# A change to a kernel

A Trainium2 kernel in raw Bass. Each change is traced through the code before it is run; then its result is given, and at the end why.

## The inputs

From the reference program:

~~~python
D_MODEL = 1024
BATCH = 1
SEQ = 256
DEPTH = 2
HEAD_DIM = 64
CHUNK = 64
Q_BLOCK = 128
N_HEADS_A = 8
N_HEADS_B = 8
N_HEADS_C = 8
N_HEADS_D = 8
N_KV_D = 2
LEFT_CHUNKS_C = 8
REL_CLIP = 128
WINDOW_D = 128
WINDOW_CHUNKS_D = WINDOW_D // CHUNK
D_FF = 2816
D_PLE = 256
EPS = 1e-6
NEG = -1e30
A_W = N_HEADS_A * HEAD_DIM
B_W = N_HEADS_B * HEAD_DIM
C_W = N_HEADS_C * HEAD_DIM
D_W = N_HEADS_D * HEAD_DIM
KV_W = N_KV_D * HEAD_DIM
MIX_EVEN = A_W + B_W
MIX_ODD = C_W + D_W
IN_EVEN = 3 * A_W + N_HEADS_A + 3 * B_W
IN_ODD = 3 * C_W + D_W + 2 * KV_W
kernel_name = 'hybrid_streaming_fox_sb_chunk_swa'
_drawn_inputs = setup_inputs
def setup_inputs(seed: int = 0) -> dict:
    key = jax.random.key(seed)
    ks = jax.random.split(key, 24)
    f32 = jnp.float32
    ne = (DEPTH + 1) // 2
    no = DEPTH // 2
    def w(k, shape, fan_in):
        return jax.random.normal(k, shape, f32) * fan_in ** -0.5
    def gain(k, shape):
        return 1.0 + 0.01 * jax.random.normal(k, shape, f32)
    return {
        'x': jax.random.normal(ks[0], (BATCH, SEQ, D_MODEL), f32),
        'p': jax.random.normal(ks[1], (DEPTH, BATCH, SEQ, D_PLE), f32),
        'ln_ffn1': gain(ks[2], (DEPTH, D_MODEL)),
        'w_ffn1_gu': w(ks[3], (DEPTH, D_MODEL, 2 * D_FF), D_MODEL),
        'w_ffn1_down': w(ks[4], (DEPTH, D_FF, D_MODEL), D_FF),
        'ln_mix': gain(ks[5], (DEPTH, D_MODEL)),
        'w_in_even': w(ks[6], (ne, D_MODEL, IN_EVEN), D_MODEL),
        'b_forget': 1.0 + 5.0 * jax.random.uniform(ks[7], (ne, N_HEADS_A), f32),
        'w_out_even': w(ks[8], (ne, MIX_EVEN, D_MODEL), MIX_EVEN),
        'w_in_odd': w(ks[9], (no, D_MODEL, IN_ODD), D_MODEL),
        'rel_bias': 0.1 * jax.random.normal(ks[10], (no, N_HEADS_C, 2 * REL_CLIP + 1), f32),
        'sinks': 0.5 * jax.random.normal(ks[11], (no, N_HEADS_D), f32),
        'w_out_odd': w(ks[12], (no, MIX_ODD, D_MODEL), MIX_ODD),
        'ln_ffn2': gain(ks[13], (DEPTH, D_MODEL)),
        'w_ffn2_gu': w(ks[14], (DEPTH, D_MODEL, 2 * D_FF), D_MODEL),
        'w_ffn2_down': w(ks[15], (DEPTH, D_FF, D_MODEL), D_FF),
        'ln_ple': gain(ks[16], (DEPTH, D_MODEL)),
        'w_ple_gate': w(ks[17], (DEPTH, D_MODEL, D_MODEL), D_MODEL),
        'w_ple_proj': w(ks[18], (DEPTH, D_PLE, D_MODEL), D_PLE),
        'ln_final': gain(ks[19], (D_MODEL,)),
    }
def setup_inputs(seed=0):
    import zlib
    import numpy as np
    out = dict(_drawn_inputs(seed))
    spreads = {}
    factors = {'ln_ffn1': 8.0,
     'ln_mix': 8.0,
     'rel_bias': 31.774,
     'sinks': 7.806,
     'ln_ffn2': 8.0,
     'ln_ple': 64.0,
     'ln_final': 32.215}
    for name, (base, spread) in spreads.items():
        noise = np.random.default_rng([zlib.crc32(name.encode()), seed]).standard_normal(out[name].shape)
        drawn = base * np.exp(spread * noise) if base else spread * noise
        out[name] = __import__('jax').numpy.asarray(drawn.astype(out[name].dtype))
    for name, factor in factors.items():
        out[name] = (out[name] * factor).astype(out[name].dtype)
    return out
~~~

## The kernel

This version passes the check below. Parts that the changes do not touch are left out, as marked.

~~~python
from contextlib import ExitStack
import concourse.bass as bass
from concourse import mybir
ALU = mybir.AluOpType
ACT = mybir.ActivationFunctionType
AX_X = mybir.AxisListType.X
F32 = mybir.dt.float32
F32R = mybir.dt.float32r
BF16 = mybir.dt.bfloat16
I32 = mybir.dt.int32
P = 128
D_MODEL, SEQ, D_FF, D_PLE, DEPTH = 1024, 256, 2816, 256, 2
HD = 64
HEADS = 8
GROUP_W = HEADS * HD
CHUNK = 64
REL_CLIP = 128
KD = D_MODEL // P
KF = D_FF // P
KPLE = D_PLE // P
TOK = SEQ // P
EPS = 1e-6
BIG = 1e30
RING = 4
CH = KD * 256
# ... lines 26 to 29 left out
SCALE = HD ** -0.5
class Phase:
    def __init__(self, kind, layer, which, c0, chunks, units):
        self.kind, self.layer, self.which, self.c0, self.chunks = kind, layer, which, c0, chunks
# ... lines 34 to 37 left out
        for kind, which, chunks, unit in (
            ("gu", 0, 2 * KF // 2, CH // 2), ("down", 0, 2 * KD, CH_DOWN // 2),
            ("in", 0, 12 if layer == 0 else 9, CH // 2), ("out", 0, 4, CH // 2),
            ("gu", 1, 2 * KF // 2, CH // 2), ("down", 1, 2 * KD, CH_DOWN // 2),
            ("proj", 0, 1, CH // 2), ("gate", 0, 4, CH // 2),
        ):
# ... lines 44 to 51 left out
        scale = -SCALE if neg else SCALE
# ... lines 53 to 75 left out
X_BANK = 2
# ... lines 77 to 80 left out
    for ph in phases:
# ... lines 82 to 103 left out
def trunk(nc, x, p, ln_ffn1, w_ffn1_gu, w_ffn1_down, ln_mix, w_in_even, b_forget, w_out_even, w_in_odd,
# ... lines 105 to 108 left out
    for ph in phases:
# ... lines 110 to 116 left out
    with ExitStack() as ctx:
        def sb(name, shape, dt):
            return ctx.enter_context(nc.sbuf_tensor(name, shape, dt))
        def sem(name):
            return ctx.enter_context(nc.semaphore(name))
        xT = sb("xT", [P, KD, SEQ], F32)
        xsA = sb("xsA", [P, KD, 2, SEQ], F32R)
        raw = sb("raw", [P, RING, CH], F32)
        wsp = sb("wsp", [P, RING, 2, CH], F32R)
        with ExitStack() as region:
            osp = region.enter_context(nc.sbuf_tensor("osp", [P, KD, 2, SEQ], F32R))
            qT = region.enter_context(nc.sbuf_tensor("qT", [P, 8, SEQ], F32))
            kT = region.enter_context(nc.sbuf_tensor("kT", [P, 8, SEQ], F32))
# ... lines 130 to 132 left out
        with ExitStack() as region:
            xin = region.enter_context(nc.sbuf_tensor("xin", [P, TOK, D_MODEL], F32))
            gin = region.enter_context(nc.sbuf_tensor("gin", [P, P], F32))
            proj = region.enter_context(nc.sbuf_tensor("proj", [P, KD, SEQ], F32))
            yT = region.enter_context(nc.sbuf_tensor("yT", [P, KD, SEQ], F32))
            yN = region.enter_context(nc.sbuf_tensor("yN", [P, TOK, D_MODEL], F32))
            rel_sb = region.enter_context(nc.sbuf_tensor("rel_sb", [HEADS, 3 * P], F32))
# ... lines 140 to 142 left out
        with ExitStack() as region:
            pin = region.enter_context(nc.sbuf_tensor("pin", [P, TOK, D_PLE], F32))
            gain_rows = region.enter_context(nc.sbuf_tensor("gain_rows", [P, D_MODEL], F32))
            region.enter_context(nc.sbuf_tensor("pin_pad", [P, 6 * 2 * SEQ - TOK * D_PLE - D_MODEL], F32))
            psp = region.enter_context(nc.sbuf_tensor("psp", [P, KPLE, 2, SEQ], F32R))
# ... lines 148 to 155 left out
        ident = sb("ident", [P, P], F32)
        cumtri = sb("cumtri", [P, 2 * P], F32)
        negtri = sb("negtri", [P, P], F32)
        negones = sb("negones", [P, P], F32)
        gains = sb("gains", [P, (4 * DEPTH + 1) * KD], F32)
# ... lines 161 to 167 left out
        ssum = sb("ssum", [P, 2], F32)
        rstd = sb("rstd", [P, SEQ], F32)
        rdiag = sb("rdiag", [P, TOK, P], F32)
# ... lines 171 to 175 left out
        rfin = sb("rfin", [P, TOK], F32)
        wf_raw = sb("wf_raw", [P, KD, HEADS], F32)
        wf = sb("wf", [P, 2, KD, HEADS], F32R)
        bf = sb("bf", [P, HEADS], F32)
        nsink = sb("nsink", [P, HEADS], F32)
        fl = sb("fl", [P, TOK, HEADS], F32)
        fa = sb("fa", [P, TOK, HEADS], F32)
        logf = sb("logf", [P, TOK, HEADS], F32)
        fcum = sb("fcum", [P, TOK, HEADS], F32)
        negmax = sb("negmax", [P, 2, 2], F32)
        rowsum = sb("rowsum", [P, 4, 2], F32)
        rinv = sb("rinv", [P, 4, 2], F32)
        ps = ctx.enter_context(nc.psum_tensor("ps", [P, 8, 512], F32))
        BANK_S, BANK_PT, BANK_F = 4, 6, 7
        BANK_O = (3, 7)
        BANK_COL, BANK_ROW = 7, 6
        landed = [sem(f"landed{s}") for s in range(RING)]
        hi = sem("hi")
# ... lines 194 to 201 stand in the diff
        gains_t, gains_ready = sem("gains_t"), sem("gains_ready")
        gu_cross, gu_sum, gu_norm = sem("gu_cross"), sem("gu_sum"), sem("gu_norm")
        gu_silu, gu_prod, gu_hi, gu_lo = sem("gu_silu"), sem("gu_prod"), sem("gu_hi"), sem("gu_lo")
        resid, xs_hi, xs_lo = sem("resid"), sem("xs_hi"), sem("xs_lo")
        sq_ready, sq_added = sem("sq_ready"), sem("sq_added")
        col_done, row_done = sem("col_done"), sem("row_done")
        nstep, rcol_ready, rdiag_ready, rstd_ready = sem("nstep"), sem("rcol_ready"), sem("rdiag_ready"), sem("rstd_ready")
        qk_ready, v_ready = sem("qk_ready"), sem("v_ready")
        f_biased = sem("f_biased")
        wf_hi, wf_lo, fl_done, f_step, f_act = sem("wf_hi"), sem("wf_lo"), sem("fl_done"), sem("f_step"), sem("f_act")
        half_resid, tile_half = sem("half_resid"), sem("tile_half")
        fcum_done, fk_done, bias_ready = sem("fcum_done"), sem("fk_done"), sem("bias_ready")
        chunk_bias, chunk_mask = sem("chunk_bias"), sem("chunk_mask")
        sink_set = sem("sink_set")
        k_swapped = sem("k_swapped")
        scores_done, logits_ready = sem("scores_done"), sem("logits_ready")
        exp_done, pt_done, pt_ready = sem("exp_done"), sem("pt_done"), sem("pt_ready")
        sb_abs, sb_e, sb_log, sb_sp, incl_done, sb_a = sem("sb_abs"), sem("sb_e"), sem("sb_log"), sem("sb_sp"), sem("incl_done"), sem("sb_a")
        norm_step, probs_ready, pv_done = sem("norm_step"), sem("probs_ready"), sem("pv_done")
        os_hi, os_lo = sem("os_hi"), sem("os_lo")
        p_t, p_hi, p_lo = sem("p_t"), sem("p_hi"), sem("p_lo")
        proj_ready, g_norm, g_sig, g_prod = sem("proj_ready"), sem("g_norm"), sem("g_sig"), sem("g_prod")
        in_gain, x_natural, row_gate, row_prod, row_sum = sem("in_gain"), sem("x_natural"), sem("row_gate"), sem("row_prod"), sem("row_sum")
        row_squared, row_scaled, rfin_ready = sem("row_squared"), sem("row_scaled"), sem("rfin_ready")
        y_low, y_high, stored = sem("y_low"), sem("y_high"), sem("stored")
# ... lines 227 to 233 stand in the diff
            col = (norm % 4) * DEPTH * KD + (norm // 4) * KD + m if norm < 4 * DEPTH else 4 * DEPTH * KD + m
            return gains[:, col:col + 1]
        def stream(norm):
            return xsB if norm == 4 else xsA
        heads = [(layer, group, h) for layer in range(DEPTH) for group in range(2) for h in range(HEADS)]
        is_sb = [layer == 0 and group == 1 for layer, group, h in heads]
        soft_no = [sum(not s for s in is_sb[:g]) for g in range(len(heads))]
        stick_no = [sum(is_sb[:g]) for g in range(len(heads))]
        def head_q(g):
            _, group, h = heads[g]
            r = HD * (h % 2)
            return slice(r, r + HD), 4 * group + h // 2
# ... lines 246 to 250 left out
        def keys_of(t):
            return slice(0, P) if t == 0 else slice(P, LOGITS)
        def prob_cols(t, sink=0):
            first, n = ((0, P), (P + 1, 2 * P))[t]
# ... lines 255 to 285 left out
        def weight_source(ph, r):
            i = ph.layer
            if ph.kind == "gu":
                w = (w_ffn1_gu, w_ffn2_gu)[ph.which]
                pair, up = r
                return w[i].rearrange("(k p) n -> p k n", p=P)[:, :, bass.ds(pair * 256 + up * D_FF, 256)]
            if ph.kind == "down":
                w = (w_ffn1_down, w_ffn2_down)[ph.which]
                m, half = r
                return w[i].rearrange("(k p) n -> p k n", p=P)[:, half * (KF // 2):(half + 1) * (KF // 2), bass.ds(m * P, P)]
            if ph.kind == "in":
                w = (w_in_even, w_in_odd)[i]
                if i == 1 and r >= 6:
                    r = (8, 6, 7)[r - 6]
                col = r * 256 + (HEADS if i == 0 and r >= 6 else 0)
                return w[0].rearrange("(k p) n -> p k n", p=P)[:, :, col:col + 256]
            if ph.kind == "out":
                w = (w_out_even, w_out_odd)[i]
                return w[0].rearrange("(k p) n -> p k n", p=P)[:, :, r * 256:(r + 1) * 256]
            if ph.kind == "gate":
                return w_ple_gate[i].rearrange("(k p) n -> p k n", p=P)[:, :, r * 256:(r + 1) * 256]
            return w_ple_proj[i].rearrange("(k p) n -> p k n", p=P)
        block = ctx.enter_context(nc.Block())
        @block.sync
        def _(sp):
            def load(ph, r, c, lap=0):
                if not (isinstance(lap, int) and c < RING):
                    sp.wait_ge(lo, 2 * (c - RING) + 2 + 2 * RING * lap)
# ... lines 314 to 333 stand in the diff
                    for r in range(ph.chunks - 2, ph.chunks):
                        load(ph, (r // 2, r % 2), c0 + r)
                elif ph.kind == "down":
                    with sp.Fori(0, ph.chunks // RING) as i:
                        for r in range(RING):
                            load(ph, (2 * i + r // 2, r % 2), c0 + r, lap=i)
                else:
                    for r in range(ph.chunks):
                        load(ph, r, c0 + r)
            out_rows = out[0].rearrange("(t p) d -> p t d", p=P)
            for t in range(TOK):
                sp.wait_ge(y_high, t + 1)
                sp.dma_start(out_rows[:, t, D_MODEL // 2:], yN[:, t, D_MODEL // 2:]).then_inc(stored, 16)
            sp.wait_ge(stored, 2 * 16 * TOK)
        @block.gpsimd
        def _(pool):
            made = [0]
            def const(ins):
                made[0] += 1
                ins.then_inc(consts, 1)
            def settle():
                pool.wait_ge(consts, made[0])
# ... lines 356 to 414 left out
        def _(act):
            ptr = [0]
            def split_unit(u, ph, lap=0):
                c, half = u // 2, u % 2
# ... lines 419 to 421 left out
                if half == 0 and not (u == 0 and isinstance(lap, int)) or u == 1 and isinstance(lap, int):
                    act.wait_ge(landed[s], 16 * (c // RING + 1) + 16 * lap)
                if half == 0:
                    if c >= RING:
                        act.wait_ge(tile_done, tile_end[c - RING] + 2 * RING * lap)
                act.activation(wsp[:, s, 0, half * n:(half + 1) * n], raw[:, s, half * n:(half + 1) * n],
                               ACT.Copy).then_inc(hi, 1)
            def phase_of(u):
                return [ph for ph in phases if ph.c0 <= u // 2][-1]
            def advance(to):
                while ptr[0] < min(to, 2 * n_chunks):
                    split_unit(ptr[0], phase_of(ptr[0]))
                    ptr[0] += 1
            state = {"T": 0}
            def hidden_step(F, T, b, f, units):
                act.wait_ge(tile_done, T)
                act.activation(cross[:], ps[:, b:b + 3:2, SEQ:], ACT.Copy).then_inc(gu_cross, 1)
# ... lines 439 to 443 left out
                act.activation(hff[:, f, 0, :], hidden[:], ACT.Copy).then_inc(gu_hi, 1)
            def gate_up(ph):
                F0, c0, T0 = ph.F0, ph.c0, state["T"]
# ... lines 447 to 457 left out
                with act.Fori(0, laps) as i:
                    for j in range(RING):
                        f = 2 + j
                        units = tuple((lambda q=ptr[0] + 2 * j + h: split_unit(q, ph, lap=i)) for h in range(2))
                        hidden_step(F0 + f + RING * i, T0 + 4 * (f // 2) + f % 2 + 3 + 2 * RING * i, gu_bank(f),
                                    RING * i + f, units)
                ptr[0] += 2 * RING * laps
# ... lines 465 to 467 left out
            def next_tile():
                state["T"] += 1
                act.wait_ge(tile_done, state["T"])
            def new_stream(norm, m):
                R = KD * norm + m
                act.wait_ge(resid, R + 1)
                act.activation(stream(norm)[:, m, 0, :], xT[:, m], ACT.Copy, scale=gain(norm, m)).then_inc(xs_hi, 1)
                if R >= KD + 2:
                    act.wait_ge(sq_added, R - KD - 1)
                act.activation(sq[:, R % 2], xT[:, m], ACT.Square).then_inc(sq_ready, 1)
            nc.scalar.preload_act_table_set("silu_and_others")
            for n, g in enumerate((ln_ffn1, ln_mix, ln_ffn2, ln_ple)):
# ... lines 480 to 512 stand in the diff
                    new_stream(norm, m)
                    if m < KD - 1:
                        advance(2 * (ph.c0 + 2 * m + 6))
            def mixer_in(ph, norm):
                if ph.layer == 1:
                    act.wait_ge(tile_done, state["T"])
                    src = bass.AP(rel_scratch, 0, [[1, P], [3 * P, HEADS], [1, 257]])
                    act.dma_start(hankel[:], src).then_inc(rel_back, 16)
                for n, (chunk, col, what, idx, scale) in enumerate(IN_TILES[ph.layer]):
                    next_tile()
                    if is_v(what):
                        if what == "v":
                            group, j, t = idx
                            start, w = GROUP_W * group + 256 * j, 256
                        else:
                            t, start, w = idx, GROUP_W, P
                        act.wait_ge(rcol_ready, norm + 1)
                        act.activation(vN[:, t, start:start + w], ps[:, in_bank(n), 0:w], ACT.Copy,
                                       scale=rcol[:, t:t + 1]).then_inc(v_ready, 1)
# ... lines 532 to 537 left out
                    if ph.layer == 1 and n == 3:
                        act.wait_ge(rel_back, 16)
                        for col, far in ((0, P), (P, 2 * P), (2 * P, P)):
                            act.activation(bias[:, :, col:col + P], hankel[:, :, far:far - P:-1], ACT.Copy,
                                           scale=-1.0).then_inc(chunk_bias, 1)
                    if ph.layer == 0 and n == 0:
                        nc.scalar.preload_act_table_set("natural_log_exp_and_others")
                        act.wait_ge(f_step, 2)
                        act.activation(fa[:], fa[:], ACT.Exp, scale=-1.0).then_inc(f_act, 1)
# ... lines 547 to 551 left out
            def weights_of(g):
# ... lines 553 to 555 left out
                for t in range(TOK):
                    act.wait_ge(logits_ready, 2 * b + t + 1)
                    row = probs[:, s, prob_cols(t, swa)]
                    act.activation(row, row, ACT.Exp, bias=negmax[:, s, t:t + 1], scale=-1.0,
                                   accum_out=rowsum[:, g % 4, t:t + 1]).then_inc(exp_done, 1)
            def attention_step(layer, i):
                first, n = 2 * HEADS * layer, 2 * HEADS
                g = first + i
                if 3 <= i and i % 2 == 1:
                    pair = (g - 3) // 2
                    act.wait_ge(pv_done, 2 * pair + 2)
                    act.activation(osp[:, pair % KD, 0, :], ps[:, BANK_O[pair % 2], 0:SEQ], ACT.Copy).then_inc(os_hi, 1)
# ... lines 568 to 672 left out
        def _(dve):
# ... lines 674 to 682 left out
            def advance(to):
                while ptr[0] < min(to, 2 * n_chunks):
                    split_unit(ptr[0], phase_of(ptr[0]))
                    ptr[0] += 1
# ... lines 687 to 702 left out
            def gate_up(ph):
                F0, T0 = ph.F0, state["T"]
# ... lines 705 to 723 left out
            def next_tile():
                state["T"] += 1
                dve.wait_ge(tile_done, state["T"])
            def low_part(norm, m):
                R = KD * norm + m
                dve.wait_ge(xs_hi, R + 1)
                xs = stream(norm)
                dve.wait_ge(resid, R + 1)
                dve.scalar_tensor_tensor(xs[:, m, 1, :], xT[:, m], gain(norm, m), xs[:, m, 0, :].bitcast(F32),
                                         ALU.mult, ALU.subtract).then_inc(xs_lo, 1)
            def inverse_root(norm):
# ... lines 735 to 740 left out
                else:
                    dve.wait_ge(sq_nat, TOK)
                sums = ps[:, BANK_COL, 0:TOK] if norm else ssum[:]
                step(dve.tensor_scalar(var[:], sums, 1.0 / D_MODEL, EPS, ALU.mult, ALU.add))
                dve.tensor_scalar(nhalf[:], var[:], -0.5, None, ALU.mult).then_inc(nstep, 1)
                state["n"] += 1
                step(dve.tensor_scalar(rcol[:].bitcast(I32), var[:].bitcast(I32), 1, None, ALU.logical_shift_right))
                step(dve.tensor_scalar(rcol[:].bitcast(I32), rcol[:].bitcast(I32), -1.0, float(MAGIC), ALU.mult, ALU.add))
                def square_term(t):
                    y = rcol[:, t:t + 1]
                    return dve.tensor_scalar(rtmp[:, t:t + 1], y, y, nhalf[:, t:t + 1], ALU.mult, ALU.mult)
                def corrected(t):
                    y = rcol[:, t:t + 1]
                    return dve.tensor_scalar(y, rtmp[:, t:t + 1], 1.5, y, ALU.add, ALU.mult)
                for turn in range(3):
                    square_term(0)
                    step(square_term(1))
                    corrected(0)
                    last = corrected(1)
                    if turn < 2:
                        step(last)
                last.then_inc(rcol_ready, 1)
                dve.wait_ge(rcol_ready, norm + 1)
                if norm == 7:
# ... lines 765 to 790 stand in the diff
            dve.tensor_scalar(nsink[:], nsink[:], -1.0, None, ALU.mult).then_inc(f_step, 1)
            dve.wait_ge(wf_hi, 1)
            dve.tensor_tensor(wf[:, 1], wf_raw[:], wf[:, 0].bitcast(F32), ALU.subtract).then_inc(wf_lo, 1)
            def down(ph, norm):
                dve.wait_ge(resid, KD)
                for m in range(KD):
                    next_tile()
                    dve.scalar_tensor_tensor(tile_s[:], ps[:, m % 2, 0:SEQ], 0.5, xT[:, m], ALU.mult, ALU.add).then_inc(tile_half, 1)
                    state["h"] += 1
                    dve.wait_ge(tile_half, state["h"])
                    dve.scalar_tensor_tensor(xT[:, m], ps[:, m % 2, SEQ:], 0.5, tile_s[:], ALU.mult, ALU.add).then_inc(resid, 1)
                    if m < KD - 1:
                        advance(ptr[0] + 1)
                    low_part(norm, m)
                    if m < KD - 1:
                        advance(2 * (ph.c0 + 2 * m + 6))
            def forget_gate():
                fp = ps[:, BANK_F, 0:TOK * 2 * HEADS].rearrange("p (t s h) -> p t s h", t=TOK, s=2)
                dve.wait_ge(fl_done, 1)
                for t in range(TOK):
                    last = dve.scalar_tensor_tensor(fl[:, t], fp[:, t, 0], rcol[:, t:t + 1], bf[:], ALU.mult, ALU.add)
                last.then_inc(f_biased, 1)
                dve.wait_ge(f_biased, 1)
                for t in range(TOK):
                    last = dve.scalar_tensor_tensor(fl[:, t], fp[:, t, 1], rcol[:, t:t + 1], fl[:, t], ALU.mult, ALU.add)
# ... lines 816 to 819 left out
                dve.scalar_tensor_tensor(logf[:], fl[:], 0.0, fa[:], ALU.min, ALU.subtract).then_inc(f_step, 1)
            def mixer_in(ph, norm):
                for n, (chunk, col, what, idx, scale) in enumerate(IN_TILES[ph.layer]):
# ... lines 823 to 826 left out
                    if not is_v(what):
                        dst = (qT if what == "q" else kT)[:, idx, :]
                        if ph.layer == 1 and what == "q" and idx >= 4:
                            dve.wait_ge(dist_done, N_DIST)
                            scale = swa_scale[:, idx - 4:idx - 3]
                        dve.scalar_tensor_tensor(dst, ps[:, bank, 0:SEQ], scale, rstd[:], ALU.mult, ALU.mult).then_inc(qk_ready, 1)
# ... lines 833 to 836 left out
                    if ph.layer == 0 and n == 3:
                        dve.wait_ge(fcum_done, 1)
                        dve.tensor_copy(fcum[:], ps[:, BANK_F, 0:TOK * HEADS].rearrange("p (t h) -> p t h", t=TOK)).then_inc(f_step, 1)
# ... lines 840 to 857 left out
            def logits(g):
                layer, _, h = heads[g]
# ... lines 860 to 1023 left out
        def _(pe):
            reader = {}
            def reuse(bank):
                if bank in reader:
                    pe.wait_ge(*reader[bank])
# ... lines 1029 to 1036 left out
            def wide_product(bank, weights, moving, first, last, ready=None):
                whi, wlo = weights
                if ready is not None:
                    pe.wait_ge(*ready)
                pe.matmul(ps[:, bank, :], whi, moving.rearrange("p s t -> p (s t)"), start=first, stop=False)
                return pe.matmul(ps[:, bank, SEQ:], wlo, moving[:, 0, :], start=False, stop=last)
            def chunk_w(slot, k, col, width=256):
                base = k * width + col
                return wsp[:, slot, 0, base:base + P], wsp[:, slot, 1, base:base + P]
            def tile8(bank, slot, col, xs, xs_base=None, sem_=None, form=product, halves=None, mid=None):
                for k in range(KD):
                    if mid is not None and k == KD // 2:
                        mid()
                    if halves is not None and k % (KD // 2) == 0:
                        pe.wait_ge(lo, 2 * halves + 1 + k // (KD // 2))
                    ready = (sem_, xs_base + k + 1) if xs_base is not None else None
                    mm = form(bank, chunk_w(slot, k, col), xs[:, k], k == 0, k == KD - 1, ready)
                mm.then_inc(tile_done, 1)
                return mm
            def column_sums(norm):
                pe.wait_ge(sq_added, KD * norm)
                if norm in (2, 6):
                    pe.wait_ge(os_lo, KD * (1 + norm // 6))
                for t in range(TOK):
                    mm = pe.matmul(ps[:, BANK_COL, t:t + 1], sqsum[:, t * P:(t + 1) * P], cumtri[:, 2 * P - 1:2 * P],
                                   start=True, stop=True)
                mm.then_inc(col_done, 1)
            def spread_rows(norm):
                if norm == 2 or norm == 6:
# ... lines 1066 to 1078 stand in the diff
                        for n in range(2):
                            if ks[0] == 0:
                                reuse(n)
                            for k in ks:
                                ready = (xs_lo, KD * norm + k + 1) if n == 0 else None
                                mm = wide_product(n, chunk_w(c0 % RING, k, n * P), xs[:, k], k == 0, k == KD - 1, ready)
# ... lines 1085 to 1100 stand in the diff
                pe.wait_ge(rstd_ready, norm + 1)
# ... lines 1102 to 1115 stand in the diff
                half = KF // 2
                R0 = KD * (norm + 1)
                def row_tile(m, lap=0):
                    bank = m % 2
                    for part in range(2):
                        c = ph.c0 + 2 * m + part
                        chunk_ready(c, lap)
                        for k in range(half):
                            f = part * half + k
                            ready = (gu_lo, ph.F0 + f + 1) if m == 0 else None
                            mm = wide_product(bank, chunk_w(c % RING, k, 0, P), hff[:, f], f == 0, f == KF - 1, ready)
                    mm.then_inc(tile_done, 1)
                for m in range(2):
                    reuse(m)
                    row_tile(m)
                with pe.Fori(0, KD // 2 - 1) as i:
                    for m in (2, 3):
                        pe.wait_ge(resid, R0 + m - 1 + 2 * i)
# ... lines 1134 to 1136 left out
            def token_tile(out_, t, xs, weights):
                for k in range(KD):
# ... lines 1139 to 1142 left out
                    mm = pe.matmul(out_, xlo, w[:, 0], start=False, stop=k == KD - 1)
                return mm
            def forget_logits(xs):
                pe.wait_ge(wf_lo, 1)
                for t in range(TOK):
                    out_ = ps[:, BANK_F, 2 * HEADS * t:2 * HEADS * (t + 1)]
                    for k in range(KD):
                        mm = pe.matmul(out_, xs[:, k, 0, t * P:(t + 1) * P], wf[:, :, k, :], start=k == 0, stop=True,
                                       skip_group_check=k > 0)
                        mm = pe.matmul(out_[:, 0:HEADS], xs[:, k, 1, t * P:(t + 1) * P], wf[:, 0, k, :], start=False,
                                       stop=True, skip_group_check=True)
                mm.then_inc(fl_done, 1)
# ... lines 1155 to 1167 left out
            def mixer_in(ph, norm):
                xs = stream(norm)
# ... lines 1170 to 1289 left out
            def out_half(ph, m, half, norm):
# ... lines 1291 to 1293 left out
                for k in range(KD // 2):
                    f = KD // 2 * half + k
                    ready = (os_lo, KD * ph.layer + f + 1) if m == 0 else None
                    mm = product(bank, chunk_w(c % RING, f, (m % 2) * P), osp[:, f], k == 0, k == KD // 2 - 1, ready)
                mm.then_inc(tile_done, 1)
                reader[bank] = (half_resid, KD * ph.layer + m + 1) if half == 0 else (resid, KD * (norm + 1) + m + 1)
            def mixer_out(ph, norm):
# ... lines 1301 to 1305 left out
                for m in range(KD):
                    out_half(ph, m, 1, norm)
                    if m == 5:
                        pe.wait_ge(in_p, 16 * (ph.layer + 1))
                        for k in range(KPLE):
                            for t in range(TOK):
                                mm = pe.transpose(ps[:, 5, k * SEQ + t * P:k * SEQ + (t + 1) * P], pin[:, t, k * P:(k + 1) * P], ident[:])
                        mm.then_inc(p_t, 1)
            def ple(ph_proj, ph_gate, norm):
                for kind, m in PLE_TILES:
# ... lines 1316 to 1319 left out
                    if kind == "p":
                        if m == 0:
                            pe.wait_ge(p_lo, ph_proj.layer + 1)
                        for k in range(KPLE):
                            mm = product(bank, chunk_w(c % RING, k, m * P, D_MODEL), psp[:, k], k == 0, k == KPLE - 1)
                        mm.then_inc(tile_done, 1)
# ... lines 1326 to 1332 left out
            def ple_rows(ph_proj, ph_gate, norm):
                xs, c = stream(norm), ph_proj.c0
                pe.wait_ge(p_lo, ph_proj.layer + 1)
                chunk_ready(c)
                for i, (t, half) in enumerate(PROJ_ROWS):
# ... lines 1338 to 1340 left out
                    for k in range(KPLE):
                        first = k * D_MODEL + half * D_MODEL // 2
# ... lines 1343 to 1346 left out
                        mm = pe.matmul(out_, plo, whi, start=False, stop=k == KPLE - 1)
                    mm.then_inc(tile_done, 1)
                    reader[bank] = (proj_ready, KD * ph_proj.layer + 2 * i + 2)
                    if i == 2:
                        column_sums(norm)
                pe.wait_ge(resid, KD * (norm + 1))
                for t in range(TOK):
                    for m in range(KD):
                        mm = pe.transpose(ps[:, X_BANK + 2 * t + m // 4, (m % 4) * P:(m % 4 + 1) * P], xT[:, m, t * P:(t + 1) * P], ident[:])
                mm.then_inc(x_natural, 1)
                pe.wait_ge(xs_lo, KD * (norm + 1))
                for i, (t, r) in enumerate(GATE_ROWS):
                    bank, c = ROW_BANKS[(i + 1) % 3], ph_gate.c0 + r
                    chunk_ready(c)
                    reuse(bank)
                    view = wsp[:, c % RING, :, 0:KD * 256].rearrange("p s (k n) -> p s k n", k=KD)
# ... lines 1363 to 1387 stand in the diff
                if ph.kind == "gu":
                    gate_up(ph, norm)
                elif ph.kind == "down":
                    down(ph, norm)
                    norm += 1
                elif ph.kind == "in":
                    mixer_in(ph, norm)
                elif ph.kind == "out":
                    mixer_out(ph, norm)
                    norm += 1
                elif ph.kind == "proj" and ph.layer == DEPTH - 1:
# ... lines 1399 to 1402 left out
_INS = ['x', 'p', 'ln_ffn1', 'w_ffn1_gu', 'w_ffn1_down', 'ln_mix', 'w_in_even', 'b_forget', 'w_out_even', 'w_in_odd',
        'rel_bias', 'sinks', 'w_out_odd', 'ln_ffn2', 'w_ffn2_gu', 'w_ffn2_down', 'ln_ple', 'w_ple_gate', 'w_ple_proj',
# ... lines 1405 to 1420 left out
~~~

## The check

Each version is built for the chip and then run in the instruction-level simulator with its race detector on. The run must end, and the outputs must be finite and agree with the reference within bounds. A version can fail by a data race, a semaphore race, a deadlock, NaN or inf, wrong values, a read of memory that it has not written, or a refusal by the build. The simulator fills memory that was never written with NaN and refuses most reads of bytes that still belong to an earlier tile.

## Change 1, to the kernel above

~~~diff
--- before.py
+++ after.py
@@ -194,8 +194,9 @@
         lo = sem("lo")
         tile_done = sem("tile_done")
         in_g, in_p, in_small = sem("in_g"), sem("in_p"), sem("in_small")
-        in_x = [sem(f"in_x{t}") for t in range(TOK)]
+        in_x = [sem(f"in_x{b}") for b in range(2)]
         in_g0, in_w0, x_turned, sq_nat = sem("in_g0"), sem("in_w0"), sem("x_turned"), sem("sq_nat")
+        quarter_hi, quarter_lo = sem("quarter_hi"), sem("quarter_lo")
         in_rel, rel_out, rel_back, rel_ext = sem("in_rel"), sem("rel_out"), sem("rel_back"), sem("rel_ext")
         consts = sem("consts")
         dist_abs, dist_done = sem("dist_abs"), sem("dist_done")
@@ -227,7 +228,14 @@
         N_CONSTS, N_IDENT = 18, 2
         N_DIST = 4 + HEADS
         GU_START = 2
-        WARM, WARM_2 = 12, 16
+        WARM_GAINS, WARM_X, WARM_REST = 8, 2, 2
+        X_BANK_0 = 4
+        COPY_ORDER = (3, 0, 1, 2)
+        def row_bank(norm):
+            return 7 if norm == 0 else BANK_ROW
+        def quarter(q):
+            first = CH // 2 + q * CH // 4
+            return slice(first, first + CH // 4)
         def gu_bank(f):
             return 4 * (f // 2 % 2) + f % 2
         def gain(norm, m):
@@ -314,20 +322,26 @@
                 k, n = (KF // 2, P) if ph.kind == "down" else (KPLE, D_MODEL) if ph.kind == "proj" else (KD, 256)
                 dst = raw[:, c % RING, 0:k * n].rearrange("p (k n) -> p k n", k=k)
                 if isinstance(lap, int) and c == 0:
-                    sp.dma_start(dst[:, 0:k // 2], weight_source(ph, r)[:, 0:k // 2]).then_inc(in_w0, 16)
-                    sp.dma_start(dst[:, k // 2:], weight_source(ph, r)[:, k // 2:]).then_inc(landed[0], 16)
-                    sp.wait_ge(consts, N_CONSTS)
-                    sp.dma_start(rel_sb[:, 0:2 * REL_CLIP + 1], rel_bias[0]).then_inc(in_rel, 16)
+                    half = k // 2
+                    sp.dma_start(dst[:, 0:half], weight_source(ph, r)[:, 0:half]).then_inc(in_w0, 16)
+                    for b in range(2):
+                        cols = slice(b * D_MODEL // 2, (b + 1) * D_MODEL // 2)
+                        sp.dma_start(xin[:, :, cols], x_rows[:, :, cols]).then_inc(in_x[b], 16)
+                    sp.dma_start(dst[:, half:], weight_source(ph, r)[:, half:]).then_inc(landed[0], 16)
                 else:
                     sp.dma_start(dst, weight_source(ph, r)).then_inc(landed[c % RING], 16)
             x_rows = x[0].rearrange("(t p) d -> p t d", p=P)
-            for t in range(TOK):
-                sp.dma_start(xin[:, t, :], x_rows[:, t, :]).then_inc(in_x[t], 16)
             for ph in phases:
                 c0 = ph.c0
                 if ph.kind == "gu":
                     for r in range(RING):
                         load(ph, (r // 2, r % 2), c0 + r)
+                    if c0 == 0:
+                        sp.dma_start(wf_raw[:], w_in_even[0].rearrange("(k p) n -> p k n", p=P)[:, :, 3 * GROUP_W:3 * GROUP_W + HEADS]).then_inc(in_small, 16)
+                        sp.dma_start(bf[:], b_forget.broadcast_to([P, HEADS])).then_inc(in_small, 16)
+                        sp.dma_start(nsink[:], sinks.broadcast_to([P, HEADS])).then_inc(in_small, 16)
+                        sp.wait_ge(consts, N_CONSTS)
+                        sp.dma_start(rel_sb[:, 0:2 * REL_CLIP + 1], rel_bias[0]).then_inc(in_rel, 16)
                     with sp.Fori(0, (ph.chunks - RING - 2) // RING) as i:
                         for r in range(RING):
                             load(ph, (2 * i + (r + RING) // 2, r % 2), c0 + RING + r, lap=i)
@@ -480,33 +494,34 @@
                 rows = DEPTH * KD
                 act.dma_start(gin[n * rows:(n + 1) * rows, :], g.rearrange("l (k p) -> (l k) p", p=P)).then_inc(in_g if n else in_g0, 16)
             act.dma_start(gin[4 * DEPTH * KD:(4 * DEPTH + 1) * KD, :], ln_final.rearrange("(k p) -> k p", p=P)).then_inc(in_g, 16)
-            act.dma_start(wf_raw[:], w_in_even[0].rearrange("(k p) n -> p k n", p=P)[:, :, 3 * GROUP_W:3 * GROUP_W + HEADS]).then_inc(in_small, 16)
-            act.dma_start(bf[:], b_forget.broadcast_to([P, HEADS])).then_inc(in_small, 16)
-            act.dma_start(nsink[:], sinks.broadcast_to([P, HEADS])).then_inc(in_small, 16)
-            for t in range(TOK):
-                act.wait_ge(in_x[t], 16)
-                act.activation(yN[:, t, :], xin[:, t, :], ACT.Square, accum_out=ssum[:, t:t + 1]).then_inc(sq_nat, 1)
             def first_copies(b):
                 act.wait_ge(xs_lo, 2 * b + 2)
-                act.activation(xT[:, 2 * b:2 * b + 2, :], ps[:, 2 + b, :].rearrange("p (m t) -> p m t", m=2), ACT.Copy).then_inc(resid, 2)
+                act.activation(xT[:, 2 * b:2 * b + 2, :], ps[:, X_BANK_0 + b, :].rearrange("p (m t) -> p m t", m=2), ACT.Copy).then_inc(resid, 2)
+            advance(1)
             act.wait_ge(gains_ready, 1)
-            for b in range(4):
-                act.wait_ge(x_turned, b + 1)
-                for m in (2 * b, 2 * b + 1):
-                    act.activation(xsA[:, m, 0, :], ps[:, 2 + b, (m % 2) * SEQ:(m % 2 + 1) * SEQ], ACT.Copy,
-                                   scale=gain(0, m)).then_inc(xs_hi, 1)
-                advance(min(b + 1, 2))
-            advance(4)
-            first_copies(0)
-            first_copies(1)
+            for m in range(KD):
+                act.wait_ge(x_turned, m // 2 + 1)
+                act.activation(xsA[:, m, 0, :], ps[:, X_BANK_0 + m // 2, (m % 2) * SEQ:(m % 2 + 1) * SEQ], ACT.Copy,
+                               scale=gain(0, m)).then_inc(xs_hi, 1)
+                if m == 4:
+                    act.wait_ge(landed[0], 16)
+                    act.activation(wsp[:, 0, 0, quarter(0)], raw[:, 0, quarter(0)], ACT.Copy).then_inc(quarter_hi, 1)
+                if m == 5:
+                    act.activation(wsp[:, 0, 0, quarter(1)], raw[:, 0, quarter(1)], ACT.Copy).then_inc(hi, 1)
+                    ptr[0] += 1
+            advance(6)
+            first_copies(COPY_ORDER[0])
+            first_copies(COPY_ORDER[1])
+            for t in range(TOK):
+                act.activation(yN[:, t, :], xin[:, t, :], ACT.Square, accum_out=ssum[:, t:t + 1]).then_inc(sq_nat, 1)
+            advance(7)
+            first_copies(COPY_ORDER[2])
+            advance(8)
+            first_copies(COPY_ORDER[3])
             act.wait_ge(in_small, 48)
             act.activation(wf[:, 0], wf_raw[:], ACT.Copy).then_inc(wf_hi, 1)
-            advance(6)
-            first_copies(2)
-            first_copies(3)
             act.wait_ge(rel_ext, 1)
             act.dma_start(rel_scratch.ap(), rel_sb[:]).then_inc(rel_out, 16)
-            advance(2 * RING)
             def down(ph, norm):
                 for m in range(KD):
                     state["T"] += 1
@@ -765,26 +780,36 @@
                     return
                 for t in range(TOK):
                     dve.tensor_scalar(rdiag[:, t], ident[:], rcol[:, t:t + 1], None, ALU.mult).then_inc(rdiag_ready, 1)
+                if norm == 0:
+                    advance(7)
                 dve.wait_ge(row_done, norm + 1)
-                dve.tensor_scalar(rstd[:], ps[:, BANK_ROW, 0:SEQ], -1.0, None, ALU.mult).then_inc(rstd_ready, 1)
+                dve.tensor_scalar(rstd[:], ps[:, row_bank(norm), 0:SEQ], -1.0, None, ALU.mult).then_inc(rstd_ready, 1)
                 dve.wait_ge(rstd_ready, norm + 1)
             dve.memset(rtmp[:], 0.0).then_inc(gu_sum, GU_START)
             dve.wait_ge(gains_t, 1)
-            dve.tensor_copy(gains[:, 0:DEPTH * KD], ps[:, 6, 0:DEPTH * KD]).then_inc(gains_ready, 1)
+            dve.tensor_copy(gains[:, 0:DEPTH * KD], ps[:, 2, 0:DEPTH * KD]).then_inc(gains_ready, 1)
+            advance(1)
             dve.wait_ge(gains_ready, 1)
-            for b in range(4):
-                dve.wait_ge(xs_hi, 2 * b + 2)
-                for m in (2 * b, 2 * b + 1):
-                    dve.scalar_tensor_tensor(xsA[:, m, 1, :], ps[:, 2 + b, (m % 2) * SEQ:(m % 2 + 1) * SEQ], gain(0, m),
-                                             xsA[:, m, 0, :].bitcast(F32), ALU.mult, ALU.subtract).then_inc(xs_lo, 1)
-                advance(min(b + 1, 2))
+            for m in range(KD):
+                dve.wait_ge(xs_hi, m + 1)
+                dve.scalar_tensor_tensor(xsA[:, m, 1, :], ps[:, X_BANK_0 + m // 2, (m % 2) * SEQ:(m % 2 + 1) * SEQ], gain(0, m),
+                                         xsA[:, m, 0, :].bitcast(F32), ALU.mult, ALU.subtract).then_inc(xs_lo, 1)
+                if m == 4:
+                    dve.wait_ge(quarter_hi, 1)
+                    dve.tensor_tensor(wsp[:, 0, 1, quarter(0)], raw[:, 0, quarter(0)], wsp[:, 0, 0, quarter(0)].bitcast(F32),
+                                      ALU.subtract).then_inc(quarter_lo, 1)
+                if m == 5:
+                    dve.wait_ge(hi, 2)
+                    dve.tensor_tensor(wsp[:, 0, 1, quarter(1)], raw[:, 0, quarter(1)], wsp[:, 0, 0, quarter(1)].bitcast(F32),
+                                      ALU.subtract).then_inc(lo, 1)
+                    ptr[0] += 1
             dve.wait_ge(gains_t, 2)
-            dve.tensor_copy(gains[:, DEPTH * KD:], ps[:, 7, DEPTH * KD:(4 * DEPTH + 1) * KD]).then_inc(gains_ready, 1)
-            advance(4)
+            dve.tensor_copy(gains[:, DEPTH * KD:], ps[:, 3, DEPTH * KD:(4 * DEPTH + 1) * KD]).then_inc(gains_ready, 1)
+            advance(6)
             inverse_root(0)
+            advance(8)
             dve.wait_ge(in_rel, 16)
             dve.tensor_copy(rel_sb[:, 257:], rel_sb[:, 256:257].broadcast_to([HEADS, 3 * P - 257])).then_inc(rel_ext, 1)
-            advance(6)
             dve.wait_ge(consts, N_CONSTS)
             dve.tensor_scalar(dist_swa[:].bitcast(I32), dist_swa[:].bitcast(I32), NO_SIGN, None, ALU.bitwise_and).then_inc(dist_abs, 1)
             dve.wait_ge(in_small, 48)
@@ -1066,13 +1091,36 @@
                     pe.wait_ge(pt_ready, soft_no[-1] + 1 if norm == 6 else HEADS)
                 for t in range(TOK):
                     pe.wait_ge(rdiag_ready, 2 * norm + t + 1)
-                    mm = pe.matmul(ps[:, BANK_ROW, t * P:(t + 1) * P], negones[:], rdiag[:, t], start=True, stop=True)
+                    mm = pe.matmul(ps[:, row_bank(norm), t * P:(t + 1) * P], negones[:], rdiag[:, t], start=True, stop=True)
                 mm.then_inc(row_done, 1)
             def chunk_ready(c, lap=0):
                 pe.wait_ge(lo, 2 * c + 2 + 2 * RING * lap)
+            def first_tiles(ph, xs):
+                for k in range(KD):
+                    if k % 4 == 0:
+                        pe.wait_ge(lo, 1 + k // 4) if k < 4 else pe.wait_ge(quarter_lo, 1)
+                    if k == 6:
+                        pe.wait_ge(lo, 2)
+                    for n in range(2):
+                        mm = wide_product(n, chunk_w(0, k, n * P), xs[:, k], k == 0, k == KD - 1, (xs_lo, k + 1) if n == 0 else None)
+                        if k == KD - 1:
+                            mm.then_inc(tile_done, 1)
+                for r in range(1, RING):
+                    for n in range(2):
+                        bank = 4 * (r // 2) + 2 * (r % 2) + n
+                        reuse(bank)
+                        if bank == 7:
+                            pe.wait_ge(rstd_ready, 1)
+                        turn = r == 2 and n == 1
+                        if turn:
+                            pe.wait_ge(resid, 2)
+                        tile8(bank, r, n * P, xs, form=wide_product, halves=r if n == 0 else None,
+                              mid=(lambda: spread_rows(0)) if turn else None)
             def gate_up(ph, norm):
                 c0, F0 = ph.c0, ph.F0
                 xs = stream(norm)
+                if norm == 0:
+                    first_tiles(ph, xs)
                 if norm == 4:
                     chunk_ready(c0)
                     for ks in (range(KD - 2), range(KD - 2, KD)):
@@ -1085,16 +1133,14 @@
                             if k == KD - 1:
                                 mm.then_inc(tile_done, 1)
                     column_sums(norm)
-                for r in range(norm == 4, 2):
-                    if norm or r:
-                        chunk_ready(c0 + r)
+                for r in range(norm == 4, 2 if norm else 0):
+                    chunk_ready(c0 + r)
                     for n in range(2):
                         bank = 2 * r + n
                         reuse(bank)
                         tile8(bank, (c0 + r) % RING, n * P, xs, KD * norm if (r, n) == (0, 0) else None, xs_lo,
-                              form=wide_product, halves=c0 if norm == 0 and (r, n) == (0, 0) else None,
-                              mid=lambda: spread_rows(norm) if norm == 4 and n else None)
-                        if (r, n) == (0, 0) and norm:
+                              form=wide_product, mid=lambda: spread_rows(norm) if norm == 4 and n else None)
+                        if (r, n) == (0, 0):
                             column_sums(norm)
                         if (r, n) == (1, 0) and norm != 4:
                             spread_rows(norm)
@@ -1102,14 +1148,19 @@
                 pe.wait_ge(resid, KD)
                 if ph.which == 1:
                     pe.wait_ge(p_lo, ph.layer + 1)
-                with pe.Fori(0, (ph.chunks - 2) // RING) as i:
+                def chunk_tiles(r, lap):
+                    c, pair = c0 + 2 + r, 1 + r // 2
+                    chunk_ready(c, lap)
+                    for n in range(2):
+                        if r % 2 == 0:
+                            pe.wait_ge(gu_sum, F0 + 2 * (pair - 2) + n + 1 + GU_START + RING * lap)
+                        tile8(gu_bank(2 * pair) + 2 * (r % 2) + n, c % RING, n * P, xs, form=wide_product)
+                if norm == 0:
+                    for r in range(2, RING):
+                        chunk_tiles(r, 0)
+                with pe.Fori(1 if norm == 0 else 0, (ph.chunks - 2) // RING) as i:
                     for r in range(RING):
-                        c, pair = c0 + 2 + r, 1 + r // 2
-                        chunk_ready(c, lap=i)
-                        for n in range(2):
-                            if r % 2 == 0:
-                                pe.wait_ge(gu_sum, F0 + 2 * (pair - 2) + n + 1 + GU_START + RING * i)
-                            tile8(gu_bank(2 * pair) + 2 * (r % 2) + n, c % RING, n * P, xs, form=wide_product)
+                        chunk_tiles(r, i)
                 for b in range(4):
                     reader[b] = (gu_sum, F0 + KF - 1 + b % 2 + GU_START)
             def down(ph, norm):
@@ -1363,25 +1414,31 @@
                     token_tile(ps[:, bank, 0:SEQ], t, xs, lambda k: view[:, :, k, :]).then_inc(tile_done, 1)
                     reader[bank] = (row_gate, i + 1)
             pe.wait_ge(consts, N_IDENT)
-            for _ in range(WARM):
-                pe.matmul(ps[:, 0, 0:P], ident[:], ident[:], start=True, stop=True)
+            def warm(n):
+                for _ in range(n):
+                    pe.matmul(ps[:, 0, 0:P], ident[:], ident[:], start=True, stop=True)
+            warm(WARM_GAINS)
             first = DEPTH * KD
             pe.wait_ge(in_g0, 16)
-            pe.transpose(ps[:, 6, 0:first], gin[0:first, :], ident[0:first, 0:first]).then_inc(gains_t, 1)
-            for t in range(TOK):
-                pe.wait_ge(in_x[t], 16)
-                for m in range(KD):
-                    col = (m % 2) * SEQ + t * P
-                    mm = pe.transpose(ps[:, 2 + m // 2, col:col + P], xin[:, t, m * P:(m + 1) * P], ident[:])
-                    if t == TOK - 1 and m % 2 == 1:
+            pe.transpose(ps[:, 2, 0:first], gin[0:first, :], ident[0:first, 0:first]).then_inc(gains_t, 1)
+            warm(WARM_X)
+            for b in range(2):
+                pe.wait_ge(in_x[b], 16)
+                for m in range(4 * b, 4 * b + 4):
+                    for t in range(TOK):
+                        col = (m % 2) * SEQ + t * P
+                        mm = pe.transpose(ps[:, X_BANK_0 + m // 2, col:col + P], xin[:, t, m * P:(m + 1) * P], ident[:])
+                    if m % 2 == 1:
                         mm.then_inc(x_turned, 1)
+                if b == 0:
+                    warm(WARM_REST)
             pe.wait_ge(in_g, 16 * 4)
             G = (4 * DEPTH + 1) * KD
-            pe.transpose(ps[:, 7, 0:G], gin[0:G, :], ident[0:G, 0:G]).then_inc(gains_t, 1)
-            for _ in range(WARM_2):
-                pe.matmul(ps[:, 0, 0:P], ident[:], ident[:], start=True, stop=True)
-            for b in range(4):
-                reader[2 + b] = (resid, 2 * b + 2)
+            pe.transpose(ps[:, 3, 0:G], gin[0:G, :], ident[0:G, 0:G]).then_inc(gains_t, 1)
+            for b in range(2):
+                reader[2 + b] = (gains_ready, b + 1)
+            for n, b in enumerate(COPY_ORDER):
+                reader[X_BANK_0 + b] = (resid, 2 * n + 2)
             pe.wait_ge(consts, N_CONSTS)
             norm = 0
             for n, ph in enumerate(phases):
~~~

### Trace

1. Hunks in order.
   - Semaphores: `in_x` is now per column half; `quarter_hi` and `quarter_lo` are new.
   - Constants: x goes to banks 4..7 (`X_BANK_0 = 4`), `COPY_ORDER` is (3,0,1,2), and `row_bank(0)` is 7.
   - Sync: the x loads sit between the two halves of chunk 0; the `in_small` loads and `rel_sb` come after chunks 1..3.
   - Scalar: new start order, half 1 of chunk 0 in quarters, squares later.
   - Vector: the low parts wait per m; `advance(7)` sits inside `inverse_root(0)`.
   - Tensor: `first_tiles` and `chunk_tiles`, Fori from 1; gains in banks 2 and 3.

2. Are the x loads safe? `xin[:, :, cols]` with b=0 takes columns 0..511 and b=1 takes 512..1023, each with its own semaphore. PE waits `in_x[b]` and transposes m=4b..4b+3, that is columns 512b..512b+511. The Scalar squares no longer wait on `in_x`. They come after `x_turned` 4, which PE signals after both waits, so that read of `xin` is ordered.

3. Moved small loads: three DMAs give `in_small` 48, and both readers wait for 48. `rel_sb` still follows `sp.wait_ge(consts, N_CONSTS)`. `gin` needs `in_g` 64, and four DMAs give that.

4. Quarters: CH = 2048, so `quarter(0)` is 1024..1535 (k=4,5) and `quarter(1)` is 1536..2047 (k=6,7). Unit 0 makes hi 1 and lo 1; quarter 1 makes hi 2 and lo 2. Vector waits `quarter_hi` 1, then hi 2. PE waits lo 1 at k=0, `quarter_lo` 1 at k=4 and lo 2 at k=6. The reload of slot 0 waits lo 2, which comes from the later Vector instruction; the Trainium skill gives Vector as strict FIFO, so quarter 0 is behind it as well. `ptr` becomes 2 on both engines.

5. PE banks: chunk 0 goes to banks 0,1; r=1 to 2,3; r=2 to 4,5; r=3 to 6,7. These equal `gu_bank(0..3)` with its +2 for up. Readers of banks 2,3 are `gains_ready` 1,2. Copies run in bank order 7,4,5,6 with resid 2,4,6,8, matching `reader[X_BANK_0 + b]`. Bank 7 carries the row sums after resid 2, and tile (3,1) waits `rstd_ready` 1 before overwriting it. The `start` flags in step with k act on different banks.

6. Could the start hang? Scalar: six units, copies of banks 7 and 4, squares, unit 6, copy 5, unit 7, copy 6. Vector: six units, `sq_nat` 2, rdiag, unit 6, then `row_done` 1. PE at r=2, n=1 needs resid 6, which needs only unit 6 on Scalar; its mid point needs `rdiag_ready` 2, issued before Vector's row wait. At r=3, n=0 PE needs lo 7, then lo 8. Unit 7 on Vector follows `inverse_root(0)`, whose row sum PE already issued. There is no cycle.

7. Tile counts: `first_tiles` gives 8, `chunk_tiles` r=2,3 give 4, four laps of 8 give 32: 44 as before. Lap 0, r=2 is chunk 4: `chunk_ready` needs lo 10, and bank 0 waits `gu_sum` 3. The first Fori trip, i=1, r=0 is chunk 6 (c=2, lap 1): lo 6+8 = 14. The last, i=4, r=3 is chunk 21: 12+32 = 44. All correct.

8. Vector enters gate_up with `ptr` 8 where it was 6; the lines of its gate_up are left out. Scalar enters at 8 in both versions. Nothing printed shows a dependence on 6.

9. Does the finer wait in the low parts keep engines off one bank? Before, Vector waited `xs_hi, 2 * b + 2`, so Scalar had finished both reads of bank 2+b. Now it is `dve.wait_ge(xs_hi, m + 1)`, with reads of `ps[:, X_BANK_0 + m // 2, ...]`.
   - m=0: Scalar reads bank 4, columns 0..255, and raises xs_hi to 1. Scalar goes on to m=1, `x_turned` 1 being already met, reading bank 4, columns 256..511. Vector, released by xs_hi 1, reads bank 4, columns 0..255.
   - m=2, 4 and 6 repeat this in banks 5, 6 and 7. At m=4 Scalar's quarter copy comes before m=5, so timing there may part them, but no wait does.
   - m=7: Vector's read waits xs_hi 8, after Scalar's last read; only the even m are exposed.

10. Does any line order Scalar's m=1 read against Vector's m=0 read? Scalar's loop waits only on `x_turned` and `landed[0]`; the `xs_lo` wait is in `first_copies`, after the loop. Vector's next wait, xs_hi 2, comes after its m=0 read. So the pair is unordered, on the same bank and all four quadrants. The Trainium skill's PSUM page says two engines on one bank and quadrant at once raise `PSUM_COLLISION`, Scalar read with Vector read included and disjoint columns too, and colliding readers mostly get wrong data.

11. Other bank pairs: `first_copies(b)` waits xs_lo 2b+2, with the largest value met first (8, for bank 7), so Vector is off each bank before Scalar copies it. PE overwrites those banks only after resid. Vector's copy of bank 3 runs while PE is on banks 0 and 1. These close.

12. Weighing: arithmetic, counts and waits hold except for the read pair of step 9. Both accesses are reads, so values stay right if the check models only byte conflicts; a checker that treats a PSUM bank as one resource stops there first, at bank 4. The removed pairwise wait was exactly the one ordering it. The forecast is a PSUM bank conflict between Scalar and Vector, with real doubt over whether a pair of reads is reported.

Verdict before the run: it fails with a data race (chance of passing: 45 in 100).

### Result

The version failed with a data race.

~~~text
PsumBankConflict: PSUM bank conflict (core 0): DVE READ(ps) and the earlier Activation READ(ps) both use PSUM bank 4, partitions 0-31, and nothing orders them: the earlier instruction is Activation instruction #8 and engine DVE is only synchronized with Activation instructions through #7.
Prior Instruction I-819 : ACT Activation wait:S[x_turned]>=1 out=[dt.float32r@xsA_set+512:[[4096, 128], [1, 256]]] in=[dt.float32@ps_set+2304:[[4096, 128], [1, 256]], 0, dt.float32@gains_set+1:[[72, 128], [1, 1]], 0] func=ActivationFunctionType.Copy  update:S[xs_hi]++1
Current Instruction I-2647 : DVE TensorScalarPtr wait:S[xs_hi]>=1 out=[dt.float32r@xsA_set+256:[[4096, 128], [1, 256]]] in=[dt.float32@ps_set+2048:[[4096, 128], [1, 256]], dt.float32@gains_set:[[72, 128], [1, 1]], dt.float32@xsA_set:[[4096, 128], [1, 256]]] op0=AluOpType.mult reverse0=False op1=AluOpType.subtract reverse1=False apply_transpose=False is_tensor_scalar_addr=False is_scalar_tensor_tensor=True is_tensor_tensor_scan=False negate_second_output=False  update:S[xs_lo]++1
~~~

## Trying a fix

Steps 9 and 10 found it: I-819 is Scalar's m=1 read of bank 4, and I-2647 is Vector's m=0 read, released by `xs_hi` 1. The wait must cover both reads of a pair, so it returns to the count of the bank's odd m.

~~~diff
--- before.py
+++ after.py
@@ -792,5 +792,5 @@
             dve.wait_ge(gains_ready, 1)
             for m in range(KD):
-                dve.wait_ge(xs_hi, m + 1)
+                dve.wait_ge(xs_hi, 2 * (m // 2) + 2)
                 dve.scalar_tensor_tensor(xsA[:, m, 1, :], ps[:, X_BANK_0 + m // 2, (m % 2) * SEQ:(m % 2 + 1) * SEQ], gain(0, m),
                                          xsA[:, m, 0, :].bitcast(F32), ALU.mult, ALU.subtract).then_inc(xs_lo, 1)
~~~

Vector now waits for `xs_hi` 2, 2, 4, 4, 6, 6, 8, 8, so Scalar has left each bank first. At m=4 Vector waits for 6; Scalar reaches that through `landed[0]` and its own quarter copy, with no wait on Vector in between, so no cycle forms. The quarter waits keep their counts. A hidden second fault remains possible, chiefly in the left-out Vector `gate_up`, which starts with `ptr` at 8. Chance of passing: 84 in 100.

The patched version passed the check.

The run confirms that pairing the `xs_hi` wait clears the conflict and uncovers no other fault; the patched version was not run on a chip. It cures the fault. It gives up Vector's even-m read beside Scalar's odd-m one, and holds m=4 behind `quarter(0)`. "The wait must cover both reads" is too strong: Scalar waiting for `xs_lo` m before each odd m would also part them.

## Why change 1 failed

Engines must be kept apart by PSUM bank and quadrant, reads against reads included. The rule comes from the message and from the Trainium skill's PSUM page, which measured wrong data for Scalar-read with Vector-read, on disjoint columns too, so on a chip the fault is real when the two reads overlap in time. Before the change, `dve.wait_ge(xs_hi, 2 * b + 2)` held Vector until Scalar had left the bank.

The trace in hindsight. The forecast was right. Step 9 decided it, and step 10 confirmed that no wait parts the two reads.

The result settles step 12's doubt whether a pair of reads is reported: it is. Step 9's later pairs, in banks 5, 6 and 7, have the same shape, but the failing run stopped at bank 4, so they were not shown on their own. Step 8 rested on Vector's left-out `gate_up` lines. The patched version enters with the same `ptr` of 8 and passed.

To carry over. When a wait between two engines that share a PSUM bank is loosened or split into finer waits, check that every access of the one to that bank and quadrant is still ordered against those of the other: even read against read collides, on disjoint columns too.
